# A change to a kernel

A Trainium2 kernel in Tile. Each change is traced through the code before it is run; then its result is given, and at the end why.

## The inputs

From the reference program:

~~~python
D_MODEL = 1024
BATCH = 1
SEQ = 512
DEPTH = 2
CHUNK = 64
Q_BLOCK = 128
MEM_LEN = 256
N_MIXERS = 2
ROPE_THETA = 500000.0
LN_EPS = 1e-5
DEEPNORM_ALPHA = (2.0 * DEPTH) ** 0.25
DEEPNORM_BETA = (8.0 * DEPTH) ** -0.25
DIFF_HEADS = 8
DIFF_HEAD_DIM = 64
DIFF_ROPE_DIM = DIFF_HEAD_DIM // 4
MLA_HEADS = 8
MLA_Q_RANK = 256
MLA_KV_RANK = 256
MLA_ROPE_DIM = 32
MLA_NOPE_DIM = 96
MLA_V_DIM = 128
IDX_HEADS = 16
IDX_DIM = 64
IDX_ROPE_DIM = IDX_DIM // 4
IDX_TOPK_MAX = 256
MEM_HEADS = 4
MEM_HEAD_DIM = D_MODEL // MEM_HEADS
N_GROUPS = 4
EXPERTS_PER_GROUP = 4
N_EXPERTS = N_GROUPS * EXPERTS_PER_GROUP
EXPERT_TOP_K = 2
EXPERT_FF = 512
N_DIFF_LAYERS = (DEPTH + 1) // 2
N_DSA_LAYERS = DEPTH // 2
kernel_name = "hybrid_diff_dsa_hmoe_deepnorm_encoder"
~~~

The reference program's inputs, by name, type and shape:

~~~text
x: float32 [1, 512, 1024]
mem: float32 [1, 256, 1024]
positions: int32 [1, 512]
a_w_in: float32 [1, 1024, 3072]
a_lambda: float32 [1, 4, 64]
a_subln_g: float32 [1, 128]
a_w_out: float32 [1, 1024, 1024]
b_w_in: float32 [1, 1024, 624]
b_q_norm_g: float32 [1, 256]
b_kv_norm_g: float32 [1, 256]
b_w_uq: float32 [1, 256, 1024]
b_w_qidx: float32 [1, 256, 1024]
b_w_uk: float32 [1, 8, 256, 96]
b_w_uv: float32 [1, 8, 256, 128]
b_w_out: float32 [1, 1024, 1024]
mem_w_kv: float32 [1024, 2048]
xa_w_q: float32 [2, 1024, 1024]
xa_w_out: float32 [2, 1024, 1024]
moe_w_group: float32 [2, 1024, 4]
moe_b_group: float32 [2, 4]
moe_w_expert: float32 [2, 1024, 16]
moe_b_expert: float32 [2, 16]
moe_w_gate: float32 [2, 16, 1024, 512]
moe_w_up: float32 [2, 16, 1024, 512]
moe_w_down: float32 [2, 16, 512, 1024]
ln_g: float32 [2, 3, 1024]
ln_b: float32 [2, 3, 1024]
~~~

## The kernel

This version passes the check below. Parts that the changes do not touch are left out, as marked.

~~~python
import math
import re
from contextlib import ExitStack
import numpy as np
import concourse.bass as bass
import concourse.tile as tile
from concourse import mybir
from concourse._compat import with_exitstack
from concourse.masks import make_identity
F32 = mybir.dt.float32
F32R = mybir.dt.float32r
F16 = mybir.dt.float16
BF16 = mybir.dt.bfloat16
I32 = mybir.dt.int32
AF = mybir.ActivationFunctionType
ALU = mybir.AluOpType
AX = mybir.AxisListType
ENG = mybir.EngineType
P = 128
D = 1024
KD = D // P
S = 512
NT = S // P
MEM = 256
FF = 512
NE = 16
CHUNK = 64
EPS = 1e-5
ALPHA = (2.0 * 2) ** 0.25
NEG = -1.0e30
TOPK = 128
CAP = 128
NONE = 600
BIG = 4096.0
NX = 6
S0 = 2
DBL = (5, 11)
HP = 400
FILL = [["q2"], ["v1", "q3"], ["q4"], ["v2", "q5"], ["m0", "q6"], ["v3", "q7"], ["m1", "m2"], ["m3"]]
NFIRST = 3
NSEC = 4
SCH = 1
PREST = 2
EX = 7
DSA = ("P0 P1 F0 P2 F1 q0 P3 F2 q1 F3 s0 s1 q2 s2 q3 s3 u0 u1 u2 u3 "
       "k0 k1 k2 k3 k4 k5 k6 k7 v0 v1 v2 v3 x1 a0 x2 a1 x3 a2 a3")
LNS = 768
WB = 6
RB = 3
MDEP = 6
TWO_PI = 2.0 * math.pi
C1 = 6.28125
C2 = float(np.float32(np.round((TWO_PI - C1) * 2.0 ** 19) / 2.0 ** 19))
C3 = float(np.float32(TWO_PI - C1 - C2))
RMAGIC = 1.5 * 2.0 ** 23
PI_IN = 3.1415925
IF_ENG = [ENG.PE, ENG.DVE, ENG.Activation, ENG.Pool, ENG.SP]
@with_exitstack
def encoder(ctx: ExitStack, tc: tile.TileContext, I, out, taps=None):
    nc = tc.nc
    taps = taps or {}
    const = ctx.enter_context(tc.tile_pool(name="const", bufs=1))
    sb = ctx.enter_context(tc.tile_pool(name="sb", bufs=2))
    ps = ctx.enter_context(tc.tile_pool(name="ps", bufs=2, space=bass.MemoryType.PSUM))
    dr = ctx.enter_context(tc.tile_pool(name="dr", bufs=1, space=bass.MemoryType.DRAM))
    def mm(name):
        return ps.tile([P, 512], F32, tag="mm", name=name, bufs=2)
    def tp(name):
        return ps.tile([P, 512], F32, tag="tp", name=name, bufs=2)
    def sc2(name):
        return ps.tile([P, 1024], F32, tag="sc", name=name, bufs=2)
    BUFS = dict(a=3, b=2, c=2, d=2, e=2, f=2, g=2)
    def t4(tag, name, shape=None, dtype=F32):
        return sb.tile(shape or [P, 1024], dtype, tag=tag, name=name, bufs=BUFS[tag])
    def t2(tag, name, shape=None, dtype=F32):
        return sb.tile(shape or [P, 512], dtype, tag=tag, name=name, bufs=BUFS[tag])
    def act8(name, shape, dtype=F32R):
        return sb.tile(shape, dtype, tag="act", name=name, bufs=8)
    def w8(name, shape, dtype=F32R):
        return sb.tile(shape, dtype, tag="W", name=name, bufs=WB)
    def r8(name, shape):
        return sb.tile(shape, F32, tag="R", name=name, bufs=RB)
    class Tall:
        def __init__(self, name, dtype=F32R):
            self.t = [act8(f"{name}{q}", [P, 4, S], dtype) for q in range(2)]
        def __call__(self, k, c=slice(0, S)):
            return self.t[k // 4][:, k % 4, c]
    def small(name, shape, dtype=F32, bufs=2):
        return sb.tile(shape, dtype, tag="_" + re.sub(r"\d+", "", name), name=name, bufs=bufs)
    def tap(name, t_ap):
        if name in taps:
            nc.sync.dma_start(taps[name], t_ap)
    ctx.enter_context(tc.manual_schedule(engines={ENG.SP, ENG.Pool}))
    ident = const.tile([P, P], F32, name="ident")
    make_identity(nc, ident)
    junk = const.tile([P, 1024], BF16, name="junk")
    iota = sb.tile([P, P], F32, tag="e", name="iotaw", bufs=BUFS["e"])
    nc.gpsimd.iota(iota, pattern=[[1, P]], base=0, channel_multiplier=0, allow_small_or_imprecise_dtypes=True)
    iota16 = const.tile([P, P], F16, name="iota16")
    nc.vector.tensor_copy(iota16, iota)
    pidx = const.tile([P, 1], F32, name="pidx")
    nc.gpsimd.iota(pidx, pattern=[[0, 1]], base=0, channel_multiplier=1, allow_small_or_imprecise_dtypes=True)
    tokm = const.tile([P, NT], F16, name="tokm")
    tokf = const.tile([P, NT], F32, name="tokf")
# ... lines 105 to 107 left out
    iotab = const.tile([P, P], F32, name="iotab")
    nc.vector.tensor_scalar(iotab, iota, BIG, None, op0=ALU.add)
    tri = const.tile([P, P], BF16, name="tri")
    nc.vector.tensor_scalar(tri, iota, pidx, None, op0=ALU.is_gt)
    iota_w = iota
    iota = const.tile([P, NE], F32, name="iota")
    nc.vector.tensor_copy(iota, iota_w[:, 0:NE])
    ones_b = const.tile([P, P], BF16, name="ones_b")
    nc.vector.memset(ones_b, 1.0)
    mrow = const.tile([1, P], BF16, name="mrow")
    nc.vector.memset(mrow[:, 0:CHUNK], NEG)
    nc.vector.memset(mrow[:, CHUNK:P], 0.0)
    mcol = const.tile([1, P], BF16, name="mcol")
    nc.vector.memset(mcol[:, 0:CHUNK], 0.0)
    nc.vector.memset(mcol[:, CHUNK:P], 1.0)
    posi = const.tile([P, NT], I32, name="posi")
    nc.gpsimd.dma_start(posi, I["positions"].rearrange("o (t p) -> p (o t)", p=P))
    CS = const.tile([P, NT, 32], F32, name="CS")
    SN = const.tile([P, NT, 32], F32, name="SN")
    CSD = const.tile([P, NT, 16], F32, name="CSD")
    SND = const.tile([P, NT, 16], F32, name="SND")
    def rope_tables():
        fr = const.tile([P, 16], F32, name="fr")
        freqs = (np.float64(500000.0) ** (-np.arange(16, dtype=np.float64) / 16.0)).astype(np.float32)
        for i in range(16):
            nc.gpsimd.memset(fr[:, i:i + 1], float(freqs[i]))
        posf = const.tile([P, NT], F32, name="posf")
        nc.vector.tensor_copy(posf, posi)
# ... lines 136 to 146 left out
        nc.vector.tensor_scalar(cang, ang, -1.0, None, op0=ALU.mult)
        nc.vector.tensor_tensor(cang, cang, ang, op=ALU.min)
        nc.vector.tensor_scalar(cang, cang, math.pi / 2, None, op0=ALU.add)
        nc.scalar.activation(SN[:, :, 16:32], ang, AF.Sin)
        nc.scalar.activation(CS[:, :, 0:16], cang, AF.Sin)
        nc.vector.tensor_copy(CS[:, :, 16:32], CS[:, :, 0:16])
        nc.vector.tensor_scalar(SN[:, :, 0:16], SN[:, :, 16:32], -1.0, None, op0=ALU.mult)
        nc.vector.tensor_copy(CSD, CS.rearrange("p t (n s) -> p t n s", s=2)[:, :, :, 0])
        nc.vector.tensor_copy(SND, SN.rearrange("p t (n s) -> p t n s", s=2)[:, :, :, 0])
    last_rsqrt = [None]
    def rsqrt(v, n, name):
        y = small("rsy" + name, [P, n])
        w = small("rsw" + name, [P, n])
        yi = small("rsi" + name, [P, n], I32)
        nc.vector.tensor_scalar(yi, v.bitcast(I32), 1, None, op0=ALU.logical_shift_right)
        nc.vector.tensor_scalar(y.bitcast(I32), yi, -1, 0x5F3759DF, op0=ALU.mult, op1=ALU.add)
        for _ in range(3):
            nc.vector.tensor_tensor(w, y, y, op=ALU.mult)
            nc.vector.scalar_tensor_tensor(w, w, -0.5, v, op0=ALU.mult, op1=ALU.mult)
            last_rsqrt[0] = nc.vector.scalar_tensor_tensor(y, w, 1.5, y, op0=ALU.add, op1=ALU.mult)
        return y
    def wsplit(raw, hi, lo, scale=None, chunks=1, eng=nc.vector):
        if scale is None:
            n = raw.shape[1] // chunks
            for c in (slice(j * n, j * n + n) for j in range(chunks)):
                nc.scalar.activation(hi[:, c], raw[:, c], AF.Copy)
                eng.tensor_tensor(lo[:, c], raw[:, c], hi[:, c].bitcast(F32), op=ALU.subtract)
        else:
            for k in range(raw.shape[1]):
                nc.scalar.activation(hi[:, k], raw[:, k], AF.Copy, scale=scale(k))
                nc.vector.scalar_tensor_tensor(lo[:, k], raw[:, k], scale(k), hi[:, k].bitcast(F32),
                                               op0=ALU.mult, op1=ALU.subtract)
        return hi, lo
    class Stream:
        def __init__(self):
            self.units, self.raw, self.n = [], {}, 0
        def add(self, name, src, shape=(P, 8, 256), scale=None, alloc=w8, depth=RB):
            loads = src if callable(src) else (lambda raw: [(raw, src)])
            self.units.append((name, loads, list(shape), scale, alloc, depth))
        def ahead(self, depth, q=nc.sync):
            for m in range(self.n, min(self.n + depth, len(self.units))):
                if m not in self.raw:
                    nm, loads, shape, _, alloc, _ = self.units[m]
                    self.raw[m] = r8(f"{nm}r", shape)
                    for sl, src in loads(self.raw[m]):
                        q.dma_start(sl, src)
        def get(self, name, chunks=1, eng=nc.vector):
            n = self.n
            nm, _, shape, scale, alloc, depth = self.units[n]
            assert nm == name, (nm, name)
            self.ahead(1)
            W = wsplit(self.raw[n], alloc(name + "h", shape), alloc(name + "l", shape), scale, chunks, eng)
            self.n += 1
            self.ahead(depth)
            return W
    U = Stream()
    def ts(t):
        return slice(t * P, (t + 1) * P)
    def mm3(o, terms):
        n = len(terms)
        for i, (lh, ll, rh, rl) in enumerate(terms):
            nc.tensor.matmul(o, lh, rh, start=i == 0, stop=False)
            nc.tensor.matmul(o, lh, rl, start=False, stop=False)
            nc.tensor.matmul(o, ll, rh, start=False, stop=i == n - 1)
    def split_evac(hi, lo, src):
        nc.scalar.activation(hi, src, AF.Copy)
        nc.vector.tensor_sub(lo, src, hi.bitcast(F32))
    def to_T(src, hT, t, name):
        pt = sc2(name)
        for k in range(8):
            nc.tensor.transpose(pt[:, k * P:(k + 1) * P], src[:, k * P:(k + 1) * P], ident)
        v = pt.rearrange("p (k n) -> p k n", k=8)
        c = slice(t * P, (t + 1) * P)
        for q in range(2):
            vq = v[:, 4 * q:4 * q + 4]
            if len(hT) == 2:
                split_evac(hT[0].t[q][:, :, c], hT[1].t[q][:, :, c], vq)
            elif q == 0:
                nc.scalar.activation(hT[0].t[q][:, :, c], vq, AF.Copy)
            else:
                nc.vector.tensor_copy(hT[0].t[q][:, :, c], vq)
    def rope(dst, src, cs, sn, n, half, name):
        c = cs.unsqueeze(1).to_broadcast([P, n, 2 * half])
        t1 = small("rpa", [P, n, 2 * half], bufs=1)
        t2 = small("rpb", [P, n, 2 * half], bufs=1)
        nc.vector.tensor_tensor(t1, src, c, op=ALU.mult)
        nc.vector.tensor_tensor(t2[:, :, 0:half], src[:, :, half:],
                                sn[:, 0:half].unsqueeze(1).to_broadcast([P, n, half]), op=ALU.mult)
        nc.vector.tensor_tensor(t2[:, :, half:], src[:, :, 0:half],
                                sn[:, half:].unsqueeze(1).to_broadcast([P, n, half]), op=ALU.mult)
        nc.vector.tensor_tensor(dst, t1, t2, op=ALU.add)
    gb_cache = {}
    def load_gb(i, j, q=nc.gpsimd):
        g = t4("a", f"g{i}{j}")
        q.dma_start(g, I["ln_g"][i, j].partition_broadcast(P))
        b = t4("a", f"b{i}{j}")
        q.dma_start(b, I["ln_b"][i, j].partition_broadcast(P))
        return g, b
    last_sq = [None]
    def ln_stats(hx, sums, name, eps=EPS):
        nmu = small(name + "m", [P, 1])
        if len(sums) == 2:
            nc.vector.tensor_scalar(nmu, sums[0], sums[1], -1.0 / D, op0=ALU.add, op1=ALU.mult)
        else:
            nc.vector.tensor_scalar(nmu, sums[0], -1.0 / D, None, op0=ALU.mult)
        ss = small(name + "s", [P, 1])
        last_sq[0] = nc.scalar.activation(junk, hx, AF.Square, bias=nmu, accum_out=ss)
        v = small(name + "v", [P, 1])
        nc.vector.tensor_scalar(v, ss, 1.0 / D, eps, op0=ALU.mult, op1=ALU.add)
        return nmu, rsqrt(v, 1, name)
    def ln_scale(hx, nmu, gb):
        nc.vector.scalar_tensor_tensor(hx, hx, nmu, gb[0], op0=ALU.add, op1=ALU.mult)
    def ln_shift(hx, rstd, gb):
        c = slice(0, LNS)
        last = nc.vector.scalar_tensor_tensor(hx[:, c], hx[:, c], rstd, gb[1][:, c], op0=ALU.mult, op1=ALU.add)
        if LNS < D:
            c = slice(LNS, D)
            nc.gpsimd.tensor_scalar(hx[:, c], hx[:, c], rstd, None, op0=ALU.mult)
            nc.gpsimd.tensor_tensor(hx[:, c], hx[:, c], gb[1][:, c], op=ALU.add)
        return last
    def wq4(ap, q):
        return ap[:, q * 256:(q + 1) * 256].rearrange("(k p) n -> p k n", p=P)
    def out_proj(oT, src, ij, name, after, R=None, pre=None):
        sums = [[small(f"{name}s{t}{hf}", [P, 1], bufs=2 * NT) for hf in range(2)] for t in range(NT)]
        gb = load_gb(*ij)
        hx = reload(src, f"{name}x")
        for hf in range(2):
            W = [U.get(f"{name}w{hf}{q}") for q in range(2)]
            for t in range(NT):
                o = mm(f"{name}o{hf}{t}")
                for q in range(2):
                    mm3(o[:, q * 256:(q + 1) * 256],
                        [(oT[0](k, ts(t)), oT[1](k, ts(t)),
                          W[q][0][:, k, :], W[q][1][:, k, :]) for k in range(8)])
                c = slice(hf * 512, hf * 512 + 512)
                nc.vector.scalar_tensor_tensor(hx[t][:, c], hx[t][:, c], ALPHA, o, op0=ALU.mult, op1=ALU.add,
                                               accum_out=sums[t][hf])
                if R:
                    router_part(R, t, hf, hx[t][:, c], f"{name}{t}{hf}")
                if hf == 1:
                    stats = ln_stats(hx[t], sums[t], f"{name}ln{t}")
                    if R:
                        router_logits(R, t, stats)
                    ln_scale(hx[t], stats[0], gb)
                    ln_shift(hx[t], stats[1], gb)
                    after(t, hx[t])
                    if pre:
                        pre(t)
    def reload(src, name, tags="abcd", q=nc.gpsimd, t0=0):
        hx = []
        for t, tag in enumerate(tags, t0):
            x = t4(tag, f"{name}{t}")
            q.dma_start(x, src[ts(t), :])
            hx.append(x)
        return hx
    def diff_attention(x_ap):
        w_in = I["a_w_in"][0]
        hT = (Tall("xTh"), Tall("xTl"))
        for t in range(NT):
            xt = t4("abcd"[t], f"x{t}")
            nc.sync.dma_start(xt, x_ap[t * P:(t + 1) * P, :])
            if t == 1:
                U.ahead(1)
            to_T(xt, hT, t, f"xT{t}")
        W0 = U.get("wqk0", chunks=4)
        rope_tables()
        lamt = t2("e", "lamt", [P, 4, 64])
        nc.gpsimd.dma_start(lamt, I["a_lambda"][0].rearrange("a d -> (a d)").partition_broadcast(P))
        lp = t2("f", "lp", [P, 2, 64])
        lv = lamt.rearrange("p (a b) d -> p a b d", b=2)
# ... lines 317 to 320 left out
        nlam = const.tile([P, 1], F32, name="nlam")
# ... lines 322 to 328 left out
        def qk_proj(h):
            W = U.get(f"wqk{h}") if h else W0
# ... lines 331 to 363 left out
        def v_proj(g):
            W = U.get(f"wv{g}")
            vs[g] = t4("b", f"V{g}", [P, NT, 256])
            for th in range(2):
                pv = mm(f"pv{g}{th}")
                for u in range(2):
                    c = ts(2 * th + u)
                    mm3(pv[:, u * 256:(u + 1) * 256],
                        [(hT[0](k, c), hT[1](k, c), W[0][:, k, :], W[1][:, k, :]) for k in range(8)])
                nc.any.tensor_copy(vs[g][:, 2 * th:2 * th + 2, :], pv.rearrange("p (u n) -> p u n", u=2))
        def attend(h):
            V = vs[h // 2][:, :, ts(h % 2)]
            Q, K = qkT[h][:, 0], qkT[h][:, 1]
            og = t2("g", f"og{h}", [P, NT, P])
            ssq = small(f"ssq{h}", [P, NT])
            for t in range(NT):
                n = (t + 1) * P
                c = ts(t)
                nm = f"{h}{t}"
                sc = sc2(f"sc{nm}").rearrange("p (c n) -> p c n", c=2)
                for cc in range(2):
                    r = slice(64 * cc, 64 * cc + 64)
                    nc.tensor.matmul(sc[:, cc, 0:n], Q[r, c], K[r, 0:n], start=True, stop=False)
                    nc.tensor.matmul(sc[:, cc, c], mrow, mcol, start=False, stop=True)
                mx = small(f"mx{nm}", [P, 2])
                nc.vector.tensor_reduce(mx, sc[:, :, 0:n], axis=AX.X, op=ALU.max)
# ... lines 390 to 392 left out
                for cc in range(2):
                    nc.scalar.activation(p_[:, cc, 0:n], sc[:, cc, 0:n], AF.Exp, bias=mx[:, cc:cc + 1],
                                         scale=0.125, accum_out=sm[:, cc:cc + 1])
                rs = small(f"rs{nm}", [P, 2])
                nc.vector.reciprocal(rs, sm)
# ... lines 398 to 403 left out
                    nc.tensor.transpose(pt[:, ts(kt)], p_[:, 0, ts(kt)], ident)
                pT = t2("f", f"pTs{nm}")
                nc.any.tensor_copy(pT[:, 0:n], pt[:, 0:n])
                po = tp(f"po{nm}")
                for kt in range(t + 1):
                    nc.tensor.matmul(po[:, 0:P], pT[:, ts(kt)], V[:, kt, :], start=kt == 0, stop=kt == t)
                nc.scalar.activation(og[:, t, :], po[:, 0:P], AF.Copy, scale=rs[:, 0:1])
                nc.scalar.activation(junk[:, 0:P], po[:, 0:P], AF.Square, scale=rs[:, 0:1],
                                     accum_out=ssq[:, t:t + 1])
            nc.vector.tensor_scalar(ssq, ssq, 1.0 / P, EPS, op0=ALU.mult, op1=ALU.add)
            rstd = rsqrt(ssq, NT, f"rms{h}")
            nc.vector.tensor_tensor(og, og, rstd.unsqueeze(2).to_broadcast([P, NT, P]), op=ALU.mult)
            pt = tp(f"oT{h}")
            for t in range(NT):
                nc.tensor.transpose(pt[:, ts(t)], og[:, t, :], ident)
            split_evac(oT[0](h), oT[1](h), pt)
        qk_proj(0)
        v_proj(0)
        qk_proj(1)
        for h in range(8):
            attend(h)
            for f in FILL[h]:
                if f[0] == "m":
                    mem_kv(int(f[1]))
                else:
                    (qk_proj if f[0] == "q" else v_proj)(int(f[1]))
        return oT
    mk_d = dr.tile([4, P, 2, MEM], F32, name="mk_d")
    mv_d = dr.tile([4, P, 2, MEM], F32, name="mv_d")
    memT = []
    def mem_T():
        mh = w8("memTh", [P, 8, MEM])
        ml = w8("memTl", [P, 8, MEM])
        for u in range(2):
            mt = t4("d", f"mem{u}")
            nc.sync.dma_start(mt, I["mem"][0, u * P:(u + 1) * P, :])
            pt = sc2(f"mT{u}")
            for k in range(8):
                nc.tensor.transpose(pt[:, k * P:(k + 1) * P], mt[:, k * P:(k + 1) * P], ident)
            v = pt.rearrange("p (k n) -> p k n", k=8)
            split_evac(mh[:, :, ts(u)], ml[:, :, ts(u)], v)
        memT.extend([mh, ml])
    def mem_kv(h):
        if not memT:
            mem_T()
        mh, ml = memT
        W = U.get(f"mwk{h}")
        o = mm(f"mk{h}")
        for dt in range(2):
            mm3(o[:, dt * MEM:(dt + 1) * MEM],
                [(W[0][:, k, dt * P:(dt + 1) * P], W[1][:, k, dt * P:(dt + 1) * P],
                  mh[:, k, :], ml[:, k, :]) for k in range(8)])
        st = t4("d", f"mks{h}", [P, 512])
        nc.any.tensor_copy(st, o)
        nc.gpsimd.dma_start(mk_d[h], st.rearrange("p (a n) -> p a n", a=2))
        W = U.get(f"mwv{h}")
        o = mm(f"mv{h}")
        for u in range(2):
            mm3(o[:, u * 256:(u + 1) * 256],
                [(mh[:, k, ts(u)], ml[:, k, ts(u)],
                  W[0][:, k, :], W[1][:, k, :]) for k in range(8)])
# ... lines 465 to 467 left out
    def mem_attention(i, hT):
        oT = (Tall(f"xoTh{i}"), Tall(f"xoTl{i}"))
        Qs = {}
        def q_proj(h):
            nm = f"{i}{h}"
            W = U.get(f"xwq{nm}")
            Q = Qs[h] = t4("a", f"xQ{nm}", [P, 2, S])
            o = [mm(f"xq{nm}{dt}") for dt in range(2)]
            for hf in range(2):
                c = slice(hf * 256, hf * 256 + 256)
                for dt in range(2):
                    mm3(o[dt][:, c], [(W[0][:, k, ts(dt)], W[1][:, k, ts(dt)], hT[0](k, c), hT[1](k, c))
                                      for k in range(8)])
            for dt in range(2):
                nc.any.tensor_copy(Q[:, dt, :], o[dt])
        def attend(h):
            nm = f"{i}{h}"
            Q = Qs[h]
# ... lines 486 to 524 left out
    h_d = dr.tile([S, D], F32, name="h_d")
    acc_d = dr.tile([S, D], F32, name="acc_d")
# ... lines 527 to 543 left out
        pc = tp(f"pc{i}")
# ... lines 545 to 565 left out
    def router_logits(R, t, stats):
        lg, rc = R["lg"][:, t, :], R["c"]
        nc.vector.scalar_tensor_tensor(lg, rc[:, 0:20], stats[0], lg, op0=ALU.mult, op1=ALU.add)
        nc.vector.tensor_tensor(lg, lg, R["lp"][:, 0:20], op=ALU.add)
        nc.vector.scalar_tensor_tensor(lg, lg, stats[1], rc[:, 20:40], op0=ALU.mult, op1=ALU.add)
    def router(i, R):
        lg = R["lg"]
        V = nc.vector
        n_ = [0]
        def T(shape, dtype=F32):
            n_[0] += 1
            if shape[1:] == [NT, NE] and dtype == F32:
                return sb.tile(shape, dtype, tag="rt", name=f"rt{i}_{n_[0]}", bufs=12)
            return sb.tile(shape, dtype, tag=f"rt{n_[0]}", name=f"rt{i}_{n_[0]}", bufs=1)
        def bc(x, n):
            return x.unsqueeze(2).to_broadcast([P, NT, n])
        def first(val, mx, n):
            m = T([P, NT, n])
            V.tensor_tensor(m, val, bc(mx, n), op=ALU.is_lt)
            V.scalar_tensor_tensor(m, m, 1000.0, iota[:, 0:n].unsqueeze(1).to_broadcast([P, NT, n]),
                                   op0=ALU.mult, op1=ALU.add)
            ix = T([P, NT])
            V.tensor_reduce(ix, m, axis=AX.X, op=ALU.min)
            oh = T([P, NT, n])
            V.tensor_tensor(oh, iota[:, 0:n].unsqueeze(1).to_broadcast([P, NT, n]), bc(ix, n), op=ALU.is_equal)
            return ix, oh
# ... lines 592 to 596 left out
        _, gsel = first(g, gm, 4)
# ... lines 598 to 610 left out
        sel = T([P, NT, 16])
        V.tensor_tensor(sel, oh1, oh2, op=ALU.add)
# ... lines 613 to 623 left out
        V.scalar_tensor_tensor(posm, pre, BIG, sel, op0=ALU.add, op1=ALU.mult)
# ... lines 625 to 709 left out
    def expert_units(i, e):
        def w(nm):
            a = I["moe_w_" + nm][i]
            return a[e] if isinstance(e, int) else a[bass.ds(e, 1)].rearrange("o a b -> (o a) b")
        us = []
        for q in range(2):
            for nm in ("gate", "up"):
                us.append((w(nm)[:, q * 256:(q + 1) * 256].rearrange("(k p) f -> p k f", p=P), [P, 8, 256]))
        for q in range(2):
            us.append((w("down")[q * 256:(q + 1) * 256, :].rearrange("(k p) f -> p k f", p=P), [P, 2, 1024]))
        return us
    last_ix = [None]
    def slot_tokens(pos, nm):
        o = tp(f"pi{nm}")
        for t in range(NT):
            oh = sb.tile([P, P], F16, tag="oh", name=f"oh{nm}{t}", bufs=2)
            nc.vector.tensor_scalar(oh, iota16, pos[:, t:t + 1], None, op0=ALU.is_equal)
            nc.tensor.matmul(o[:, 0:1], oh, tokm[:, t:t + 1], start=t == 0, stop=t == NT - 1)
        idx = small(f"ix{nm}", [P, 1], I32)
        last_ix[0] = nc.vector.tensor_scalar(idx, o[:, 0:1], float(NONE), None, op0=ALU.add)
        return idx
    def slots(who, cv, e, base, nm, dt=I32):
# ... lines 732 to 738 left out
        for t in range(NT):
            oh = sb.tile([P, P], F32, tag="ohf", name=f"oh{nm}{t}", bufs=2)
# ... lines 741 to 750 left out
    def gather_begin(nm):
        x = t4("a", f"xg{nm}")
        nc.gpsimd.memset(x, 0.0)
        return x
    def gather(idx, x):
        nc.gpsimd.indirect_dma_start(out=x, out_offset=None, in_=h_d[:, :],
                                     in_offset=bass.IndirectOffsetOnAxis(ap=idx[:, 0:1], axis=0),
                                     bounds_check=S - 1, oob_is_err=False)
    def gathered_T(x, nm, both=None):
        if both is None:
            xh = t4("b", f"xh{nm}", [P, 8, P], F32R)
            xl = t4("c", f"xl{nm}", [P, 8, P], F32R)
        else:
            xh, xl = both
        pt = sc2(f"xgT{nm}")
        for k in range(8):
            nc.tensor.transpose(pt[:, ts(k)], x[:, ts(k)], ident)
        split_evac(xh, xl, pt.rearrange("p (k n) -> p k n", k=8))
        return xh, xl
    def ff_half(q, xT, W, nm):
        xh, xl = xT
        pg = mm(f"pg{nm}{q}")
        pu = mm(f"pu{nm}{q}")
        for j, o in enumerate((pg, pu)):
            U = W(2 * q + j)
            mm3(o[:, 0:256], [(xh[:, k, :], xl[:, k, :], U[0][:, k, :], U[1][:, k, :]) for k in range(8)])
        hid = t2("f", f"hid{nm}{q}", [P, 256])
        with tc.high_priority(offset=HP):
            nc.scalar.activation(hid, pg[:, 0:256], AF.Silu)
            nc.vector.tensor_tensor(hid, hid, pu[:, 0:256], op=ALU.mult)
        return hid
    def hid_T(q, hid, nm):
        pt = tp(f"hT{nm}{q}")
        for f in range(2):
            nc.tensor.transpose(pt[:, ts(f)], hid[:, ts(f)], ident)
        hs = t2("e", f"hs{nm}{q}", [P, 2, 256], F32R)
        with tc.high_priority(offset=HP):
            split_evac(hs[:, 0], hs[:, 1], pt[:, 0:256])
        return hs
    def put_back(y, py, ix, sw):
        nc.scalar.activation(y[:, 0:512], py[:, 0:512], AF.Copy, scale=sw)
        nc.vector.tensor_scalar(y[:, 512:1024], py[:, 512:1024], sw, None, op0=ALU.mult)
        nc.gpsimd.indirect_dma_start(out=acc_d[:, :], out_offset=bass.IndirectOffsetOnAxis(ap=ix[:, 0:1], axis=0),
                                     in_=y, in_offset=None, bounds_check=S - 1, oob_is_err=False,
                                     compute_op=ALU.add)
    def ff_down(hT, W, ix, sw, nm):
        py = sc2(f"py{nm}")
        D_ = [W(4), W(5)]
        for n in range(2):
            c = slice(n * 512, (n + 1) * 512)
            mm3(py[:, c], [(hT[f // 2][:, 0, ts(f % 2)], hT[f // 2][:, 1, ts(f % 2)],
                            D_[f // 2][0][:, f % 2, c], D_[f // 2][1][:, f % 2, c]) for f in range(4)])
        put_back(t4("d", f"y{nm}"), py, ix, sw)
    def down_part(q, py, hs, Dq):
        for f in range(2):
            for n in range(2):
                c = slice(n * 512, (n + 1) * 512)
                for k, (a, b) in enumerate(((0, 0), (0, 1), (1, 0))):
                    nc.tensor.matmul(py[:, c], hs[:, a, ts(f)], Dq[b][:, f, c], start=q == f == k == 0,
                                     stop=q == f == 1 and k == 2)
    PERM, XU = {}, {}
    def moe(i, R, before, after, first):
        rt = router(i, R)
        xg, xT = {}, {}
        blocks = {p: ([p, NE + DBL.index(p)] if p in DBL else [p]) for p in range(NE)}
        for v in range(2):
            xg[v] = gather_begin(f"{i}_{v}")
        posm = next(rt)
        SX = {}
        def place(v):
            p = v if v < NE else DBL[v - NE]
            SX[v] = slots(who, cv, prm[:, p:p + 1], None if v < NE else float(CAP), f"{i}_{v}")
        def fetch(p):
            for v in blocks.get(p, []):
                if v not in xg:
                    xg[v] = gather_begin(f"{i}_{v}")
                if v < S0:
                    ix = slot_tokens(posm[:, :, v], f"{i}_{v}")
                else:
                    place(v)
                    ix = SX[v][0]
                gather(ix, xg[v])
        def turn(p):
            for v in blocks.get(p, []):
                xT[v] = gathered_T(xg.pop(v), f"{i}_{v}")
        def block(j):
            nm = f"{i}_x{j}"
            ix, sw, _ = slots(who, cv, xtra["e"][:, j:j + 1], xtra["b"][:, j:j + 1], nm)
            nc.gpsimd.memset(XG, 0.0)
            gather(ix, XG)
            gathered_T(XG, nm, XT)
# ... lines 842 to 844 left out
            def W(q):
                if q not in unit:
                    src, shape = us[q]
                    view = [t.rearrange("p (a b) -> p a b", a=shape[1]) for t in [XR[q % 2]] + X[q % 3]]
                    nc.sync.dma_start(view[0], src)
                    wsplit(*view)
                    unit[q] = view[1:]
                return unit[q]
# ... lines 853 to 855 left out
        def extra(j):
            with tc.If(nx > j):
                block(j)
                if j + 1 < NX:
                    extra(j + 1)
        def last_select():
            sel = t2("g", f"bsel{i}", [P, S], F32R)
            ix = small(f"lx{i}", [P, 1])
            nc.vector.tensor_copy(ix, SX[NE - 1][0])
            for t in range(NT):
                nc.vector.tensor_scalar(sel[:, ts(t)], iota16, float(t * P), ix, op0=ALU.add, op1=ALU.is_equal)
            return sel, SX[NE - 1][2]
# ... lines 868 to 874 left out
        for p in range(NE):
# ... lines 876 to 878 left out
            def W(j):
                if j not in unit:
                    if p == 0 and j < len(first):
                        unit[j] = first[j]
                    elif p < S0:
                        with tc.issue_after(ix0):
                            unit[j] = U.get(f"mw{i}_{p}_{j}")
                    else:
                        unit[j] = U.get(f"mw{i}_{p}_{j}")
                return unit[j]
            h = [ff_half(0, xT[v], W, n) for v, n in zip(bl, nm)]
# ... lines 890 to 897 left out
            if p + 3 == NE:
                sel, wsel = last_select()
            if len(bl) == 1:
                h1 = ff_half(1, xT.pop(p), W, nm[0])
                hT = [hid_T(0, h[0], nm[0])]
                turn(p + 1)
                hT.append(hid_T(1, h1, nm[0]))
                if p + 1 < NE:
                    ff_down(hT, W, *SX[p][:2], nm[0])
            else:
                h1, hT = [], []
                for k, v in enumerate(bl):
                    hT.append(hid_T(0, h[k], nm[k]))
                    h1.append(ff_half(1, xT.pop(v), W, nm[k]))
                    if k == 0:
                        turn(p + 1)
                py = [sc2(f"py{n}") for n in nm]
                for k in range(2):
                    down_part(0, py[k], hT[k], W(4))
                    hT[k] = hid_T(1, h1[k], nm[k])
                for k, v in enumerate(bl):
                    down_part(1, py[k], hT[k], W(5))
                    put_back(t4("d", f"y{nm[k]}"), py[k], *SX[v][:2])
            if p == EX:
                XR = [act8(f"XR{i}{q}", [P, 2048], F32) for q in range(2)]
                X = [[(act8, w8)[k](f"X{i}{q}{k}", [P, 2048]) for k in range(2)] for q in range(3)]
                XG = gather_begin(f"{i}_x")
                XT = (t4("b", f"Xh{i}", [P, 8, P], F32R), t4("c", f"Xl{i}", [P, 8, P], F32R))
                nx = nc.values_load(xtra["n"][0:1, 0:1], engines=IF_ENG, min_val=0, max_val=NX)
                extra(0)
        nm = nm[0]
        W(4), W(5)
        hx = reload(acc_d, f"mhx{i}", "aaab")
        gb = (t4("c", f"mg{i}"), t4("b", f"mb{i}"))
        for j in range(2):
            nc.sync.dma_start(gb[j], I[("ln_g", "ln_b")[j]][i, 2].partition_broadcast(P))
        py = sc2(f"py{nm}")
        yh, yl = (t4("d", f"by{v}{i}", [P, D], F32R) for v in "hl")
        for n in range(2):
            c = slice(n * 512, (n + 1) * 512)
            mm3(py[:, c], [(hT[f // 2][:, 0, ts(f % 2)], hT[f // 2][:, 1, ts(f % 2)],
                            W(4 + f // 2)[0][:, f % 2, c], W(4 + f // 2)[1][:, f % 2, c]) for f in range(4)])
            with tc.high_priority(offset=HP):
                split_evac(yh[:, c], yl[:, c], py[:, c])
        sums = small(f"ms{i}", [P, NT])
        nmu = small(f"mn{i}", [P, NT])
        ss = small(f"mq{i}", [P, NT])
        for t in range(NT):
            pc = sc2(f"pc{nm}{t}")
            for n in range(2):
                c = slice(n * 512, (n + 1) * 512)
                nc.tensor.matmul(pc[:, c], sel[:, ts(t)], yh[:, c], start=True, stop=False)
                nc.tensor.matmul(pc[:, c], sel[:, ts(t)], yl[:, c], start=False, stop=True)
            nc.vector.scalar_tensor_tensor(hx[t], pc, wsel[:, t, 1:2], hx[t], op0=ALU.mult, op1=ALU.add,
                                           accum_out=sums[:, t:t + 1])
            nc.vector.tensor_scalar(nmu[:, t:t + 1], sums[:, t:t + 1], -1.0 / D, None, op0=ALU.mult)
            nc.scalar.activation(junk, hx[t], AF.Square, bias=nmu[:, t:t + 1], accum_out=ss[:, t:t + 1])
            ln_scale(hx[t], nmu[:, t:t + 1], gb)
        before()
        nc.vector.tensor_scalar(ss, ss, 1.0 / D, EPS / ALPHA ** 2, op0=ALU.mult, op1=ALU.add)
        rstd = rsqrt(ss, NT, f"mln{i}")
        for t in range(NT):
            last = ln_shift(hx[t], rstd[:, t:t + 1], gb)
            after(t, hx[t])
        return last
    def dsa(hT, W3):
        Wq, Wkv, Wr = W3
        cT = [act8(f"cT{x}", [P, 4, S]) for x in "hl"]
        krT = t2("f", "krT", [64, S], F32R)
        kiT = [t2("g", "kiTa", [P, S]), t2("f", "kiTb", [P, S])]
        for u in range(2):
            nc.gpsimd.memset(kiT[u][64 * (1 - u):64 * (1 - u) + 64, :], 0.0)
        widx = const.tile([P, NT, 16], F32, name="widx")
        pbs = {}
        def compress_mm(t):
            c = ts(t)
            pb = pbs[t] = sc2(f"bp{t}")
            p1, p2 = pb[:, 0:512], pb[:, 512:624]
            for j, W in enumerate((Wq, Wkv)):
                mm3(p1[:, j * 256:(j + 1) * 256],
                    [(hT[0](k, c), hT[1](k, c), W[0][:, k, :], W[1][:, k, :]) for k in range(8)])
            mm3(p2, [(hT[0](k, c), hT[1](k, c), Wr[0][:, k, :], Wr[1][:, k, :]) for k in range(8)])
        def compress(t):
            c = ts(t)
            pb = pbs.pop(t)
            p1, p2 = pb[:, 0:512], pb[:, 512:624]
            ss = small(f"bss{t}", [P, 2])
            for j in range(2):
                nc.scalar.activation(junk[:, 0:256], p1[:, j * 256:(j + 1) * 256], AF.Square, accum_out=ss[:, j:j + 1])
            nc.vector.tensor_scalar(ss, ss, 1.0 / 256, EPS, op0=ALU.mult, op1=ALU.add)
            rstd = rsqrt(ss, 2, f"brs{t}")
            cn = t2("e", f"bcn{t}", [P, 512])
            for j in range(2):
                nc.scalar.activation(cn[:, j * 256:(j + 1) * 256], p1[:, j * 256:(j + 1) * 256], AF.Copy,
                                     scale=rstd[:, j:j + 1])
            nc.scalar.activation(widx[:, t, :], p2[:, 96:112], AF.Copy, scale=1.0 / 32)
            kk = small(f"bkk{t}", [P, 192], bufs=1)
            rope(kk[:, 0:32].unsqueeze(1), p2[:, 0:32].unsqueeze(1), CS[:, t], SN[:, t], 1, 16, f"brk{t}")
            nc.scalar.activation(kk[:, 80:128], p2[:, 48:96], AF.Copy)
            rope(kk[:, 64:80].unsqueeze(1), p2[:, 32:48].unsqueeze(1), CSD[:, t], SND[:, t], 1, 8, f"bri{t}")
# ... lines 998 to 1010 left out
        def qproj(W, t, n, half, cs, sn, dst, name):
            c = ts(t)
            pq = sc2(f"{name}p{t}")
            for hf in range(2):
                hs = slice(hf * 512, hf * 512 + 512)
                mm3(pq[:, hs], [(cT[0][:, k, c], cT[1][:, k, c], W[0][:, k, hs], W[1][:, k, hs])
                                for k in range(2)])
            d = D // n
# ... lines 1019 to 1023 left out
            for u in range(2):
# ... lines 1025 to 1028 left out
                if u:
                    nc.vector.tensor_copy(dst.t[u][:, :, c], v)
                else:
                    nc.scalar.activation(dst.t[u][:, :, c], v, AF.Copy)
        qiT = Tall("qiT", F32)
        qT = Tall("bqT", F32)
        W2 = {}
        def qi(t):
            if "qi" not in W2:
                W2["qi"] = U.get("bwqi")
            qproj(W2["qi"], t, 16, 8, CSD, SND, qiT, "qi")
        def uq(t):
            if "uq" not in W2:
                W2["uq"] = U.get("bwuq")
            qproj(W2["uq"], t, 8, 16, CS, SN, qT, "uq")
# ... lines 1044 to 1072 left out
        def uk(h):
            if "uk" not in W2:
                W2["uk"] = U.get("bwuk")
            Wuk = W2["uk"]
            o = mm(f"bk{h}")
            nc.tensor.matmul(o, emb, krT, start=True, stop=False)
            for k in range(2):
                for a, b in ((0, 0), (0, 1), (1, 0)):
                    nc.tensor.matmul(o, Wuk[a][:, k, h, :], cT[b][:, 2 + k, :], start=False,
                                     stop=k == 1 and a == 1)
            nc.scalar.activation(kT(h), o, AF.Copy)
        V = []
# ... lines 1085 to 1099 left out
        def topk(t):
            m = masks[t]
            for r in range(TOPK // 8):
                m8 = small(f"m8{t}{r}", [P, 8], bufs=4)
                nc.vector.max(m8, m)
                nc.vector.match_replace(out=m, in_to_replace=m8, in_values=m, imm_value=3.0e8 * NEG)
            nc.vector.tensor_scalar(m, m, 3.0e8 * NEG, NEG, op0=ALU.not_equal, op1=ALU.mult)
# ... lines 1107 to 1153 left out
    gsub = const.tile([P, 1], F32, name="gsub")
    gq = const.tile([P, 2], F32, name="gq")
    gkv = const.tile([P, 2], F32, name="gkv")
    def plan():
        def k256(ap, c):
            return ap[:, c:c + 256].rearrange("(k p) n -> p k n", p=P)
        def k2(ap):
            return ap.rearrange("(k p) n -> p k n", p=P)
        w_in = I["a_w_in"][0]
        def qk(h):
            def loads(raw):
                return [(raw[:, :, ts(j)],
                         w_in[:, j * D + h * P:j * D + (h + 1) * P].rearrange("(k p) n -> p k n", p=P))
                        for j in range(2)]
            U.add(f"wqk{h}", loads)
        def v(g):
            U.add(f"wv{g}", k256(w_in, 2 * D + g * 256))
        def m(h):
            U.add(f"mwk{h}", k256(I["mem_w_kv"], h * 256))
            U.add(f"mwv{h}", k256(I["mem_w_kv"], D + h * 256))
        for f in ["q0", "v0", "q1"] + sum(FILL, []):
            dict(q=qk, v=v, m=m)[f[0]](int(f[1]))
        def proj(name, ap, scale=None):
            for hf in range(2):
                for q in range(2):
                    U.add(f"{name}w{hf}{q}", k256(ap, hf * 512 + q * 256), scale=scale)
        def bq(k):
            return gq[:, k:k + 1]
        def bkv(k):
            return gkv[:, k:k + 1]
        def heads(ap, w):
            def loads(raw):
                if w < P:
                    nc.gpsimd.memset(raw[:, :, :, 0:P - w], 0.0)
                return [(raw[:, k, :, P - w:], ap[:, ts(k), :].rearrange("h p n -> p h n")) for k in range(2)]
            return loads
        for i in range(2):
            if i == 0:
                proj("op0", I["a_w_out"][0], lambda k: gsub)
            else:
                w_b = I["b_w_in"][0]
                U.add("bwq", k256(w_b, 0))
                U.add("bwkv", k256(w_b, 256))
                U.add("bwr", w_b[:, 512:624].rearrange("(k p) n -> p k n", p=P), (P, 8, 112),
                      alloc=lambda name, shape: t4("d", name, shape, F32R))
                U.add("bwqi", k2(I["b_w_qidx"][0]), (P, 2, D), bq)
# ... lines 1200 to 1206 left out
            for n in range(6 * NE):
                p, j = divmod(n, 6)
                def loads(raw, i=i, p=p, j=j):
                    if (i, p) not in XU:
                        e = p
                        if p >= S0:
                            e = nc.values_load(PERM[i][0:1, p:p + 1], engines=[ENG.SP], min_val=0, max_val=NE - 1)
                        XU[i, p] = expert_units(i, e)
                    return [(raw, XU[i, p][j][0])]
                U.add(f"mw{i}_{p}_{j}", loads, (P, 8, 256) if j < 4 else (P, 2, 1024),
                      alloc=(act8, w8)[n % 7 % 2], depth=min(RB, (6 * S0 if n < 6 else 6 * NE) - n - 1))
    plan()
    nc.gpsimd.dma_start(gsub, I["a_subln_g"].rearrange("o d -> d o"))
    nc.gpsimd.dma_start(gq, I["b_q_norm_g"].rearrange("o (k p) -> p (o k)", p=P))
    nc.gpsimd.dma_start(gkv, I["b_kv_norm_g"].rearrange("o (k p) -> p (o k)", p=P))
    x_ap = I["x"][0]
    h2_d = dr.tile([S, D], F32, name="h2_d")
    oT = diff_attention(x_ap)
    nl = 2
    for i in range(nl):
        hT = (Tall(f"hTh{i}"), Tall(f"hTl{i}"))
        def after0(t, h):
            tap(f"ln{i}0_{t}", h)
            nc.gpsimd.dma_start(h_d[ts(t), :], h)
            to_T(h, hT, t, f"hT{i}{t}")
        if i == 0:
            out_proj(oT, x_ap, (i, 0), f"op{i}", after0)
        else:
            out_proj(oT, h2_d, (i, 0), f"op{i}", after0)
        oT = mem_attention(i, hT)
        R = router_begin(i)
        def after1(t, h):
            tap(f"ln{i}1_{t}", h)
            nc.gpsimd.dma_start(h_d[ts(t), :], h)
            nc.sync.dma_start(acc_d[ts(t), :], h)
        first = []
        def pre(t):
            if t < NFIRST:
                first.append(U.get(f"mw{i}_0_{t}"))
        out_proj(oT, h_d, (i, 1), f"xp{i}", after1, R, pre)
        gT = []
        def before():
            if i + 1 < nl:
                U.ahead(RB, nc.gpsimd)
                gT.extend([Tall("gTh"), Tall("gTl")])
        def after2(t, h):
            tap(f"ln{i}2_{t}", h)
            if i + 1 == nl:
                nc.sync.dma_start(out[0, ts(t), :], h)
            else:
                nc.sync.dma_start(h2_d[ts(t), :], h)
                to_T(h, gT, t, f"gT{i}{t}")
        end = moe(i, R, before, after2, first)
        if i + 1 < nl:
            with tc.issue_after(end.ins):
                W3 = [U.get(n, eng=e) for n, e in (("bwq", nc.vector), ("bwkv", nc.gpsimd), ("bwr", nc.gpsimd))]
            oT = dsa(gT, W3)
_INS = ["x", "mem", "positions", "a_w_in", "a_lambda", "a_subln_g", "a_w_out",
        "b_w_in", "b_q_norm_g", "b_kv_norm_g", "b_w_uq", "b_w_qidx", "b_w_uk", "b_w_uv", "b_w_out",
        "mem_w_kv", "xa_w_q", "xa_w_out",
        "moe_w_group", "moe_b_group", "moe_w_expert", "moe_b_expert", "moe_w_gate", "moe_w_up", "moe_w_down",
        "ln_g", "ln_b"]
_OUTS = [((1, 512, 1024), "float32")]
def kernel(**inputs):
    import concourse.bacc as _bacc
    from concourse.bass_utils import run_bass_kernel_spmd as _run
    nc = _bacc.Bacc("TRN2", target_bir_lowering=False, num_devices=1)
    arrays, aps = {}, {}
    for name in _INS:
        a = np.ascontiguousarray(inputs[name])
        arrays[f"in_{name}_dram"] = a
        aps[name] = nc.dram_tensor(f"in_{name}_dram", a.shape, mybir.dt.from_np(a.dtype), kind="ExternalInput").ap()
    outs = [nc.dram_tensor(f"out_{i}_dram", shape, mybir.dt.from_np(np.dtype(d)), kind="ExternalOutput").ap()
            for i, (shape, d) in enumerate(_OUTS)]
    with tile.TileContext(nc, schedule_with_timeline_sim=True) as tc:
        encoder(tc, aps, outs[0])
    r = _run(nc, [arrays], core_ids=[0])
    return r.results[0]["out_0_dram"]
~~~

## The check

Each version is built for the chip and then run in the instruction-level simulator with its race detector on. The run must end, and the outputs must be finite and agree with the reference within bounds. A version can fail by a data race, a semaphore race, a deadlock, NaN or inf, wrong values, a read of memory that it has not written, or a refusal by the build. The simulator fills memory that was never written with NaN and refuses most reads of bytes that still belong to an earlier tile. Tile gives a tile its slot at its first write; tiles of one tag take their slots in the order in which the code first writes them, while other ready work may be reordered; a deadlock over slots is found when the kernel is built.

## Change 1, to the kernel above

~~~diff
--- before.py
+++ after.py
@@ -45,6 +45,8 @@
 DSA = ("P0 P1 F0 P2 F1 q0 P3 F2 q1 F3 s0 s1 q2 s2 q3 s3 u0 u1 u2 u3 "
        "k0 k1 k2 k3 k4 k5 k6 k7 v0 v1 v2 v3 x1 a0 x2 a1 x3 a2 a3")
 LNS = 768
+TG = 2
+TLNS = 1024
 WB = 6
 RB = 3
 MDEP = 6
@@ -153,17 +155,22 @@
         nc.vector.tensor_scalar(SN[:, :, 0:16], SN[:, :, 16:32], -1.0, None, op0=ALU.mult)
         nc.vector.tensor_copy(CSD, CS.rearrange("p t (n s) -> p t n s", s=2)[:, :, :, 0])
         nc.vector.tensor_copy(SND, SN.rearrange("p t (n s) -> p t n s", s=2)[:, :, :, 0])
-    last_rsqrt = [None]
-    def rsqrt(v, n, name):
+    def rsqrt(x, n, name, mul, add):
+        v = small("rsv" + name, [P, n])
         y = small("rsy" + name, [P, n])
         w = small("rsw" + name, [P, n])
         yi = small("rsi" + name, [P, n], I32)
+        k = 2.0 ** 26
+        nc.vector.tensor_scalar(v, x, mul * k, add * k, op0=ALU.mult, op1=ALU.add)
         nc.vector.tensor_scalar(yi, v.bitcast(I32), 1, None, op0=ALU.logical_shift_right)
-        nc.vector.tensor_scalar(y.bitcast(I32), yi, -1, 0x5F3759DF, op0=ALU.mult, op1=ALU.add)
-        for _ in range(3):
-            nc.vector.tensor_tensor(w, y, y, op=ALU.mult)
-            nc.vector.scalar_tensor_tensor(w, w, -0.5, v, op0=ALU.mult, op1=ALU.mult)
-            last_rsqrt[0] = nc.vector.scalar_tensor_tensor(y, w, 1.5, y, op0=ALU.add, op1=ALU.mult)
+        nc.vector.tensor_scalar(y.bitcast(I32), yi, -1, 0x5F3759DF - 2 ** 31, op0=ALU.mult, op1=ALU.add)
+        for c in (3.0, 12.0, 768.0):
+            if n == 1:
+                nc.vector.scalar_tensor_tensor(w, y, v, y, op0=ALU.mult, op1=ALU.mult)
+            else:
+                nc.vector.tensor_tensor(w, y, y, op=ALU.mult)
+                nc.vector.tensor_tensor(w, w, v, op=ALU.mult)
+            nc.vector.scalar_tensor_tensor(y, w, -c, y, op0=ALU.add, op1=ALU.mult)
         return y
     def wsplit(raw, hi, lo, scale=None, chunks=1, eng=nc.vector):
         if scale is None:
@@ -251,16 +258,14 @@
             nc.vector.tensor_scalar(nmu, sums[0], -1.0 / D, None, op0=ALU.mult)
         ss = small(name + "s", [P, 1])
         last_sq[0] = nc.scalar.activation(junk, hx, AF.Square, bias=nmu, accum_out=ss)
-        v = small(name + "v", [P, 1])
-        nc.vector.tensor_scalar(v, ss, 1.0 / D, eps, op0=ALU.mult, op1=ALU.add)
-        return nmu, rsqrt(v, 1, name)
+        return nmu, rsqrt(ss, 1, name, 1.0 / D, eps)
     def ln_scale(hx, nmu, gb):
         nc.vector.scalar_tensor_tensor(hx, hx, nmu, gb[0], op0=ALU.add, op1=ALU.mult)
-    def ln_shift(hx, rstd, gb):
-        c = slice(0, LNS)
+    def ln_shift(hx, rstd, gb, n=LNS):
+        c = slice(0, n)
         last = nc.vector.scalar_tensor_tensor(hx[:, c], hx[:, c], rstd, gb[1][:, c], op0=ALU.mult, op1=ALU.add)
-        if LNS < D:
-            c = slice(LNS, D)
+        if n < D:
+            c = slice(n, D)
             nc.gpsimd.tensor_scalar(hx[:, c], hx[:, c], rstd, None, op0=ALU.mult)
             nc.gpsimd.tensor_tensor(hx[:, c], hx[:, c], gb[1][:, c], op=ALU.add)
         return last
@@ -410,8 +415,7 @@
                 nc.scalar.activation(og[:, t, :], po[:, 0:P], AF.Copy, scale=rs[:, 0:1])
                 nc.scalar.activation(junk[:, 0:P], po[:, 0:P], AF.Square, scale=rs[:, 0:1],
                                      accum_out=ssq[:, t:t + 1])
-            nc.vector.tensor_scalar(ssq, ssq, 1.0 / P, EPS, op0=ALU.mult, op1=ALU.add)
-            rstd = rsqrt(ssq, NT, f"rms{h}")
+            rstd = rsqrt(ssq, NT, f"rms{h}", 1.0 / P, EPS)
             nc.vector.tensor_tensor(og, og, rstd.unsqueeze(2).to_broadcast([P, NT, P]), op=ALU.mult)
             pt = tp(f"oT{h}")
             for t in range(NT):
@@ -801,9 +805,9 @@
             mm3(py[:, c], [(hT[f // 2][:, 0, ts(f % 2)], hT[f // 2][:, 1, ts(f % 2)],
                             D_[f // 2][0][:, f % 2, c], D_[f // 2][1][:, f % 2, c]) for f in range(4)])
         put_back(t4("d", f"y{nm}"), py, ix, sw)
-    def down_part(q, py, hs, Dq):
+    def down_part(q, py, hs, Dq, halves=(0, 1)):
         for f in range(2):
-            for n in range(2):
+            for n in halves:
                 c = slice(n * 512, (n + 1) * 512)
                 for k, (a, b) in enumerate(((0, 0), (0, 1), (1, 0))):
                     nc.tensor.matmul(py[:, c], hs[:, a, ts(f)], Dq[b][:, f, c], start=q == f == k == 0,
@@ -933,32 +937,33 @@
             nc.sync.dma_start(gb[j], I[("ln_g", "ln_b")[j]][i, 2].partition_broadcast(P))
         py = sc2(f"py{nm}")
         yh, yl = (t4("d", f"by{v}{i}", [P, D], F32R) for v in "hl")
+        down_part(0, py, hT[0], W(4))
         for n in range(2):
             c = slice(n * 512, (n + 1) * 512)
-            mm3(py[:, c], [(hT[f // 2][:, 0, ts(f % 2)], hT[f // 2][:, 1, ts(f % 2)],
-                            W(4 + f // 2)[0][:, f % 2, c], W(4 + f // 2)[1][:, f % 2, c]) for f in range(4)])
+            down_part(1, py, hT[1], W(5), (n,))
             with tc.high_priority(offset=HP):
                 split_evac(yh[:, c], yl[:, c], py[:, c])
-        sums = small(f"ms{i}", [P, NT])
-        nmu = small(f"mn{i}", [P, NT])
-        ss = small(f"mq{i}", [P, NT])
-        for t in range(NT):
-            pc = sc2(f"pc{nm}{t}")
-            for n in range(2):
-                c = slice(n * 512, (n + 1) * 512)
-                nc.tensor.matmul(pc[:, c], sel[:, ts(t)], yh[:, c], start=True, stop=False)
-                nc.tensor.matmul(pc[:, c], sel[:, ts(t)], yl[:, c], start=False, stop=True)
-            nc.vector.scalar_tensor_tensor(hx[t], pc, wsel[:, t, 1:2], hx[t], op0=ALU.mult, op1=ALU.add,
-                                           accum_out=sums[:, t:t + 1])
-            nc.vector.tensor_scalar(nmu[:, t:t + 1], sums[:, t:t + 1], -1.0 / D, None, op0=ALU.mult)
-            nc.scalar.activation(junk, hx[t], AF.Square, bias=nmu[:, t:t + 1], accum_out=ss[:, t:t + 1])
-            ln_scale(hx[t], nmu[:, t:t + 1], gb)
         before()
-        nc.vector.tensor_scalar(ss, ss, 1.0 / D, EPS / ALPHA ** 2, op0=ALU.mult, op1=ALU.add)
-        rstd = rsqrt(ss, NT, f"mln{i}")
-        for t in range(NT):
-            last = ln_shift(hx[t], rstd[:, t:t + 1], gb)
-            after(t, hx[t])
+        for g in range(0, NT, TG):
+            sums = small(f"ms{i}{g}", [P, TG])
+            nmu = small(f"mn{i}{g}", [P, TG])
+            ss = small(f"mq{i}{g}", [P, TG])
+            for u in range(TG):
+                t = g + u
+                pc = sc2(f"pc{nm}{t}")
+                for n in range(2):
+                    c = slice(n * 512, (n + 1) * 512)
+                    nc.tensor.matmul(pc[:, c], sel[:, ts(t)], yh[:, c], start=True, stop=False)
+                    nc.tensor.matmul(pc[:, c], sel[:, ts(t)], yl[:, c], start=False, stop=True)
+                nc.vector.scalar_tensor_tensor(hx[t], pc, wsel[:, t, 1:2], hx[t], op0=ALU.mult, op1=ALU.add,
+                                               accum_out=sums[:, u:u + 1])
+                nc.vector.tensor_scalar(nmu[:, u:u + 1], sums[:, u:u + 1], -1.0 / D, None, op0=ALU.mult)
+                nc.scalar.activation(junk, hx[t], AF.Square, bias=nmu[:, u:u + 1], accum_out=ss[:, u:u + 1])
+                ln_scale(hx[t], nmu[:, u:u + 1], gb)
+            rstd = rsqrt(ss, TG, f"mln{i}{g}", 1.0 / D, EPS / ALPHA ** 2)
+            for u in range(TG):
+                last = ln_shift(hx[g + u], rstd[:, u:u + 1], gb, TLNS)
+                after(g + u, hx[g + u])
         return last
     def dsa(hT, W3):
         Wq, Wkv, Wr = W3
@@ -984,8 +989,7 @@
             ss = small(f"bss{t}", [P, 2])
             for j in range(2):
                 nc.scalar.activation(junk[:, 0:256], p1[:, j * 256:(j + 1) * 256], AF.Square, accum_out=ss[:, j:j + 1])
-            nc.vector.tensor_scalar(ss, ss, 1.0 / 256, EPS, op0=ALU.mult, op1=ALU.add)
-            rstd = rsqrt(ss, 2, f"brs{t}")
+            rstd = rsqrt(ss, 2, f"brs{t}", 1.0 / 256, EPS)
             cn = t2("e", f"bcn{t}", [P, 512])
             for j in range(2):
                 nc.scalar.activation(cn[:, j * 256:(j + 1) * 256], p1[:, j * 256:(j + 1) * 256], AF.Copy,
@@ -1244,11 +1248,12 @@
             if t < NFIRST:
                 first.append(U.get(f"mw{i}_0_{t}"))
         out_proj(oT, h_d, (i, 1), f"xp{i}", after1, R, pre)
-        gT = []
+        gT, W3 = [], []
         def before():
             if i + 1 < nl:
                 U.ahead(RB, nc.gpsimd)
                 gT.extend([Tall("gTh"), Tall("gTl")])
+                W3.extend(U.get(n, eng=nc.gpsimd) for n in ("bwq", "bwkv"))
         def after2(t, h):
             tap(f"ln{i}2_{t}", h)
             if i + 1 == nl:
@@ -1258,8 +1263,7 @@
                 to_T(h, gT, t, f"gT{i}{t}")
         end = moe(i, R, before, after2, first)
         if i + 1 < nl:
-            with tc.issue_after(end.ins):
-                W3 = [U.get(n, eng=e) for n, e in (("bwq", nc.vector), ("bwkv", nc.gpsimd), ("bwr", nc.gpsimd))]
+            W3.append(U.get("bwr", eng=nc.gpsimd))
             oT = dsa(gT, W3)
 _INS = ["x", "mem", "positions", "a_w_in", "a_lambda", "a_subln_g", "a_w_out",
         "b_w_in", "b_q_norm_g", "b_kv_norm_g", "b_w_uq", "b_w_qidx", "b_w_uk", "b_w_uv", "b_w_out",
~~~

### Trace

1. Hunks in order.
   - New constants `TG = 2`, `TLNS = 1024`.
   - `rsqrt` takes `x, mul, add`. It gains a tile `v` (tag `_rsv…`), a scaled seed and new constants, and `last_rsqrt` goes.
   - `ln_stats` drops its own `v`. `ln_shift` gains `n=LNS`.
   - `attend` and `compress` hand raw sums to `rsqrt`.
   - `down_part` gains `halves`.
   - The tail of `moe` uses `down_part` on the two banks of `py`, calls `before()` earlier, and handles the four row tiles in two groups. `sums`, `nmu`, `ss` become `[P, 2]`, and tag `sc` is used in a new order.
   - `before` also gets `bwq` and `bwkv` (tags `W`, `R`). `bwr` is taken after `moe`, and `issue_after(end.ins)` goes.

2. Does the seed still make sense? `0x5F3759DF - 2 ** 31` is 1597463007 - 2147483648 = -550020641. For x·mul+add = 1, `v` = 2^26, bits 0x4C800000 = 1283457024, half 641728512. The sum is -1191749153, which as 32 bits is 0xB8F759DF: sign bit set and magnitude 0x38F759DF, about 1.18e-4. The wanted 2^-13 is 1.22e-4, so y is about -r with r = 1/sqrt(v). The largest finite `v` gives roughly -550e6 - 1070e6 = -1.62e9, inside int32. The VectorE page says integers go through fp32, exact only below 2^24; rounding near 1.2e9 is at most 64 units of a mantissa whose unit is 2^-23, harmless to a seed.

3. Do 3, 12, 768 converge? Write y = s·r, so w = y²v = s² at the fixed point, and Newton needs c = 3s², giving s' = -2s³. Start s = -1: c = 3, s' = 2. Then s² = 4, c = 12, s' = -16. Then s² = 256, c = 768, s' = 8192 = 2^13. Final y = 2^13/sqrt(2^26·z) = 1/sqrt(z), positive. Three Newton steps remain, the same count as the earlier code, so accuracy is kept.

4. Operands in `rsqrt`. For n = 1, `scalar_tensor_tensor(w, y, v, y, …)` uses `v` `[P, 1]` fp32 as a per-partition scalar, which VectorE accepts; it forms y·v·y. For n = 2 or 4 two plain products are used. `v` is written by the first `tensor_scalar` before the bitcast shift reads it. `w` is written before it is read, and `y` is first written by the magic line. All are SBUF tiles.

5. Do the callers pass the right things? `ln_stats`: `ss`, 1/D, eps. `attend`: `ssq`, 1/P, EPS, n = NT. `compress`: `ss`, 1/256, n = 2. Tail: 1/D and `EPS / ALPHA ** 2`, n = 2. Each equals the removed `tensor_scalar`. Is `last_rsqrt` read elsewhere? No printed line does; parts are left out, so nothing is built on that. The new `_rsv…` tags are a few words per partition and partly replace `_…v` tags; the sum over all tags cannot be formed from the print.

6. `down_part(0, py, hT[0], W(4))`: p = 15 is not in `DBL`, so `hT` is `[hid_T(0), hid_T(1)]`, each `[P, 2, 256]`. `start` is true at q = f = k = 0 for n = 0 and again for n = 1, once in each 2 KiB bank. `down_part(1, …, (0,))` then has start False, and stop at f = 1, k = 2. The products are the same twelve per bank as the `mm3` version. Could the second start clear the first group? The PSUM page says `first_mm` clears only its own bank, and c = 0:512 against 512:1024 are different banks of `sc2`.

7. The evacuation of bank 0 runs while TensorE writes bank 1 with q = 1. Different banks do not collide. `split_evac(yh[:, c], …)` for n = 0 follows bank 0's last matmul by the tracked dependency, since that matmul is already issued above it. This closes.

8. Group loop by hand. g = 0: `pc0`, `pc1` fill `sc` slots after `py`; u = 0, 1 write columns 0, 1 of `sums`, `nmu`, `ss`; `rsqrt` reads both columns of `ss`, all written. Then `after(0)`, `after(1)` call `to_T`, taking `sc` for each. g = 2: `pc2`, `pc3`, then two more `to_T`. The `sc` order is py, pc0, pc1, T0, T1, pc2, pc3, T2, T3 over two slots. T0 needs pc0 and pc1 consumed by `scalar_tensor_tensor`, and those do not need T0. pc2 needs T0 evacuated to `gT`, which needs only `gT` slots. No cycle.

9. Slots for `gT`: 4 tiles of `act`, 8 slots. Units 90 to 95 have n%7 = 6, 0, 1, 2, 3, 4, so 90, 91, 93, 95 are in `act` (8 tiles), and 92, 94 in `W` with 89 (n%7 = 5). Units 90 and 91 are finished after `ff_half(0)`. `gT` is first written in `to_T`, far later, so even 93 and 95 are released by then.

10. `bwq` and `bwkv` need four `W` tiles: those of 89 (done in `ff_down` for p = 14) and 92 (done in `ff_half(1)`). Unit 94 frees after `down_part(0)`. Nothing in the group loop waits for a `W` slot, so there is no ring.

11. Stream order: `W(4), W(5)` before the reload leave `U.n` at `bwq`, so the name assert in `get` holds for `bwq`, then `bwkv`, and `bwr` after `moe`. `U.ahead(RB, nc.gpsimd)` loads three raws into the three `R` slots. `get("bwq")` then queues the next raw, `bwqi`, on SP into bwq's slot, and `get("bwkv")` one more. SP is held in program order: could these block the `h2_d` stores for ever? They wait for the ScalarE `hi` and the Pool `lo`, which wait for raw DMAs on Pool's own earlier queue and for `W` slots from step 10. None waits for `h2_d`. Closed.

12. Pool order: `hx` reloads, raw loads, `lo` for `bwq`, `lo` for `bwkv`, then `lo` for `bwr`. With `TLNS = 1024`, `if n < D` is false, so no Pool work of `ln_shift` sits between. `bwr` takes tag `d`, whose two slots hold `yh`, `yl` until the last `pc` matmul; that matmul precedes it and needs no `bwr`. All Pool operands are SBUF.

13. `issue_after` only shaped order; the data dependencies from raw to hi to lo to matmul remain tracked by Tile. For i = 1, `before` does nothing and W3 stays empty and unused. `last` is returned from the final `ln_shift`, bound on every path.

14. Weighing: arithmetic in steps 2 and 3 is exact in scale, banks are separate, and slot orders are acyclic. The riskiest new access is the early `W3.extend(...)`, whose SP and Pool waits were followed to their ends; `W(4), W(5)` ahead of it closes the stream order and releases the raws. Some doubt stays over left-out lines and total space. The forecast is a pass.

Verdict before the run: it passes the check (chance of passing: 85 in 100).

### Result

The version passed the check.

## Why change 1 passed

A near version deadlocked:

~~~text
DeadlockException: Deadlock detected!
Tile byh0_10908 (needed by I-10928, InstActivation from kernel.py::219) is waiting for a slot of tag 'd' of pool 'sb' (bufs=2); all of that tag's slots are held by bwrh_10899, bwrl_10900.
Tile bwuqh_11910 (needed by I-11912, InstActivation from kernel.py::183) is waiting for a slot of tag 'W' of pool 'sb' (bufs=6); all of that tag's slots are held by bwkvh_10893, bwkvl_10894, bwqh_10887, bwqih_11417, bwqil_11418, bwql_10888.
If the tiles on a line above must be live at the same time, raise bufs= for their tag or give some of them another tag.
  line 1284, in kernel: with tile.TileContext(nc, schedule_with_timeline_sim=True) as tc:
~~~

From that version to this one:

~~~diff
--- before.py
+++ after.py
@@ -936,5 +936,4 @@
         for j in range(2):
             nc.sync.dma_start(gb[j], I[("ln_g", "ln_b")[j]][i, 2].partition_broadcast(P))
-        before()
         py = sc2(f"py{nm}")
         yh, yl = (t4("d", f"by{v}{i}", [P, D], F32R) for v in "hl")
@@ -945,4 +944,5 @@
             with tc.high_priority(offset=HP):
                 split_evac(yh[:, c], yl[:, c], py[:, c])
+        before()
         for g in range(0, NT, TG):
             sums = small(f"ms{i}{g}", [P, TG])
@@ -1254,5 +1254,5 @@
                 U.ahead(RB, nc.gpsimd)
                 gT.extend([Tall("gTh"), Tall("gTl")])
-                W3.extend(U.get(n, eng=nc.gpsimd) for n in ("bwq", "bwkv", "bwr"))
+                W3.extend(U.get(n, eng=nc.gpsimd) for n in ("bwq", "bwkv"))
         def after2(t, h):
             tap(f"ln{i}2_{t}", h)
@@ -1264,4 +1264,5 @@
         end = moe(i, R, before, after2, first)
         if i + 1 < nl:
+            W3.append(U.get("bwr", eng=nc.gpsimd))
             oT = dsa(gT, W3)
 _INS = ["x", "mem", "positions", "a_w_in", "a_lambda", "a_subln_g", "a_w_out",
~~~

The easiest place to break was tag `d`, with `BUFS` `d=2`. `yh`, `yl` take both slots, and `bwr` allocates its hi and lo there too: `alloc=lambda name, shape: t4("d", name, shape, F32R)`.

In the near version `before()` stood above `py` and the `split_evac` into `yh`, `yl`, and it fetched `bwr`. The message shows the result: `byh0_10908`, needed by I-10928, waits while `bwrh_10899` and `bwrl_10900` hold `d`. Those two are read in `compress_mm`, which also reads `hT`, that is `gT`. `gT` is filled by `after2` from `hx`, and `hx` needs the `pc` matmuls on `yh`, `yl`. The ring closes.

The line on `bwuqh_11910` is likely a consequence: the `bwq`, `bwkv` and `bwqi` tiles holding `W` are read only by `dsa` work.

Here `W3.append(U.get("bwr", eng=nc.gpsimd))` comes after `moe`, so `yh`, `yl` are written first and released by the last `pc` matmul, which needs no `bwr`. The kernel before the change also fetched `bwr` after `moe`. The rule is Tile's slot rule, stated in the check and shown by the message. Whether moving `before()` alone, or `bwr` alone, would suffice was not run.

On a chip. No chip run of this version is shown, and a pass in the simulator leaves that open.

The trace in hindsight. Step 12 decided it: `bwr` "takes tag `d`, whose two slots hold `yh`, `yl` until the last `pc` matmul". The near version's message names that tag and those tiles. Steps 2, 3, 6, 8, 9 and 10 recount correctly: the seed 0xB8F759DF, the factors -1, 2, -16, 8192, twelve matmuls per bank, the `sc` order, and the units by n%7.

Step 14 names the early `W3.extend(...)` as riskiest and closes it with `W(4), W(5)`; the diff between the two versions changes the `W3.extend(...)` line only by taking `bwr` out of it, and the part that deadlocked was `bwr`.

Step 5 (space, other readers of `last_rsqrt`) and the "one more" raw of step 11 rest on left-out lines; the pass settles those doubts for the build and the simulator.

To carry over. When a weight fetch is moved earlier across a phase, look up the tag its `alloc` uses and check that tiles of that tag whose results the fetch's own readers need are first written before it.
